# A change to a kernel

A Trainium2 kernel in Tile. Each change is traced through the code before it is run; then its result is given, and at the end why.

## The inputs

From the reference program:

~~~python
D_MODEL = 1024
BATCH = 1
SEQ = 256
DEPTH = 2
N_HEADS = 16
HEAD_DIM = D_MODEL // N_HEADS
ROPE_DIM = HEAD_DIM // 4
ROPE_THETA = 500000.0
ATTN_SCALE = HEAD_DIM ** -0.5
DILATED_PAIRS = ((128, 1), (512, 4), (2048, 16))
N_DIL = len(DILATED_PAIRS)
BAND_BLOCK = 128
MOBA_BLOCK = 256
MOBA_TOPK = 3
MOBA_QCHUNK = 128
D_FF = 2816
CONV_WIDTH = 3
RMS_EPS = 1e-6
N_LAYERS_A = (DEPTH + 1) // 2
N_LAYERS_B = DEPTH // 2
kernel_name = "hybrid_dilated_moba_convffn"
_drawn_inputs = setup_inputs
def setup_inputs(seed: int = 0) -> dict:
    key = jax.random.key(seed)
    ks = jax.random.split(key, 16)
    hd_all = N_HEADS * HEAD_DIM
    def w(k, shape, fan_in):
        return jax.random.normal(k, shape, jnp.float32) * fan_in ** -0.5
    def gain(k, shape):
        return 1.0 + 0.1 * jax.random.normal(k, shape, jnp.float32)
    return {
        'x': jax.random.normal(ks[0], (BATCH, SEQ, D_MODEL), jnp.float32),
        'attn_norm': gain(ks[1], (DEPTH, D_MODEL)),
        'a_w_qkv': w(ks[2], (N_LAYERS_A, D_MODEL, 3 * N_DIL * hd_all), D_MODEL),
        'a_q_norm': gain(ks[3], (N_LAYERS_A, N_DIL, HEAD_DIM)),
        'a_k_norm': gain(ks[4], (N_LAYERS_A, N_DIL, HEAD_DIM)),
        'a_w_o': w(ks[5], (N_LAYERS_A, hd_all, D_MODEL), hd_all),
        'b_w_qkv': w(ks[6], (N_LAYERS_B, D_MODEL, 3 * hd_all), D_MODEL),
        'b_q_norm': gain(ks[7], (N_LAYERS_B, HEAD_DIM)),
        'b_k_norm': gain(ks[8], (N_LAYERS_B, HEAD_DIM)),
        'b_w_o': w(ks[9], (N_LAYERS_B, hd_all, D_MODEL), hd_all),
        'ffn_norm': gain(ks[10], (DEPTH, D_MODEL)),
        'ffn_w_up': w(ks[11], (DEPTH, D_MODEL, 2 * D_FF), D_MODEL),
        'ffn_conv_w': w(ks[12], (DEPTH, CONV_WIDTH, 2 * D_FF), CONV_WIDTH),
        'ffn_conv_b': 0.01 * jax.random.normal(ks[13], (DEPTH, 2 * D_FF), jnp.float32),
        'ffn_w_down': w(ks[14], (DEPTH, D_FF, D_MODEL), D_FF),
    }
def setup_inputs(seed=0):
    import zlib
    import numpy as np
    out = dict(_drawn_inputs(seed))
    spreads = {}
    factors = {'a_q_norm': 2.836,
     'a_k_norm': 2.823,
     'b_q_norm': 3.488,
     'b_k_norm': 3.897,
     'ffn_conv_b': 5.261}
    for name, (base, spread) in spreads.items():
        noise = np.random.default_rng([zlib.crc32(name.encode()), seed]).standard_normal(out[name].shape)
        drawn = base * np.exp(spread * noise) if base else spread * noise
        out[name] = __import__('jax').numpy.asarray(drawn.astype(out[name].dtype))
    for name, factor in factors.items():
        out[name] = (out[name] * factor).astype(out[name].dtype)
    return out
~~~

## The kernel

This version passes the check below. Parts that the changes do not touch are left out, as marked.

~~~python
from contextlib import ExitStack
import numpy as np
import concourse.bass as bass
import concourse.tile as tile
from concourse import mybir
from concourse.masks import make_identity
from concourse._compat import with_exitstack
F32 = mybir.dt.float32
F32R = mybir.dt.float32r
I32 = mybir.dt.int32
AF = mybir.ActivationFunctionType
ALU = mybir.AluOpType
AX = mybir.AxisListType
P = 128
D = 1024
S = 256
NH = 16
HD = 64
NG = 3
DFF = 2816
NFB = DFF // P
PK = 8 + 128 + 128 + 2 * 8 * NFB
EPS = 1e-6
HS = 4
SW = HS * HD
NSEC = NH // HS
NEG = -1.0e30
PAIRS = ((128, 1), (512, 4), (2048, 16))
RAW, WB, QB, TB, AHEAD = 6, 8, 5, 5, 5
WARM, GN = 8, 16
LATE = 12
PUMPS = (0, 0, 0, 1, 1, 1, 1, 1, 1, 1, 1, 1, 1, 0, 1, 1)
PART_TURNS = 72
PART = {"step_A": 0, "step_C": 1, "step_B": 2, "step_T": 3, "transpose": 4}, {"step_A": 0, "step_C": 1}
PLANS = (19, 19), (19, 19), (16, 24)
EARLY_TURNS = (39, 55, 173)
DELAYS = ((1, 2, 5), (1, 2, 6)), ((0, 0, 5), (4, 6, 10)), ((0, 0, 6), (5, 7, 11)), ((0, 2, 2), (1, 2, 2))
LATER = (0, 1), (2, 3)
C_TURN = (39, 35, 33)
V_TURN = {3: (0, 2), 1: (0, 3)}
OUT_UNITS = ((0, 0), (0, 1), (1, 0), (1, 1), (0, 2), (1, 2), (0, 3), (1, 3))
OUT_ORDER = (((1, (0, 0), (0, 1)), (1, (1, 0), (1, 1), (0, 2)), (2, (0, 3)), (0, (1, 2)), (1, (0, 4)), (0, (0, 5)), (0, (0, 6)),
              (0, (0, 7)), (0, (1, 3)), (1, (1, 4)), (0, (1, 5)), (1, (1, 6)), (0, (1, 7))),
             ((1, (0, 0)), (1, (0, 1)), (1, (0, 2)), (1, (0, 3)), (1, (1, 0)), (1, (1, 1)), (1, (1, 2)), (1, (0, 4)), (1, (0, 5)), (1, (0, 6)),
              (1, (0, 7)), (1, (1, 3)), (1, (1, 4)), (0, (1, 5)), (1, (1, 6)), (0, (1, 7))))
def r32(ap):
    return ap.bitcast(F32)
class Stream:
    def __init__(self, nc, pool, srcs):
        self.nc, self.pool, self.srcs = nc, pool, srcs
        self.raw, self.parts = [], []
        self.taken = self.free = self.done = 0
        self.gone = set()
    def load(self, n=RAW):
        while len(self.raw) < min(len(self.srcs), self.done + n):
            src = self.srcs[len(self.raw)]
            t = self.pool.tile(list(src.shape), F32, name="raw", bufs=RAW)
            if len(src.shape) > 3 and src.shape[2] > 1:
                for i in range(src.shape[1]):
                    self.nc.sync.dma_start(t[:, i], src[:, i])
            else:
                self.nc.sync.dma_start(t, src)
            self.raw.append(t)
    def half(self, k):
        i, h = divmod(k, 2)
        raw = self.raw[i]
        if h == 0:
            self.parts.append([self.pool.tile(list(raw.shape), F32R, name=n, bufs=WB) for n in ("whi", "wlo")])
# ... lines 69 to 78 left out
    def start(self, n=1):
        for _ in range(n):
            if len(self.parts) < min(len(self.srcs), self.free + WB):
                raw = self.raw[len(self.parts)]
                hi = self.pool.tile(list(raw.shape), F32R, name="whi", bufs=WB)
                lo = self.pool.tile(list(raw.shape), F32R, name="wlo", bufs=WB)
                self.nc.scalar.activation(hi, raw, AF.Copy)
                self.parts.append((hi, lo))
    def finish(self, n=WB, end=None):
        while self.done < (len(self.parts) if end is None else end) and n > 0:
            n -= 1
            hi, lo = self.parts[self.done]
            self.nc.vector.tensor_sub(lo, self.raw[self.done], r32(hi))
            self.done += 1
            self.load()
    def pump(self, n=1):
        self.start(n)
        self.finish()
    def take(self, n):
        while len(self.parts) < self.taken + n:
            k = len(self.parts)
            self.pump()
            assert len(self.parts) > k
        self.taken += n
        self.finish(self.taken - self.done)
        return [(i, *self.parts[i]) for i in range(self.taken - n, self.taken)]
    def release(self, *units):
        self.gone.update(u[0] for u in units)
        while self.free in self.gone:
            self.free += 1
@with_exitstack
def trunk_kernel(ctx, tc, x, a_w_qkv, a_w_o, b_w_qkv, b_w_o, ffn_norm, ffn_w_up, ffn_w_down, pack, mask_a, mask_b,
                 x_t, out):
    nc = tc.nc
    cp = ctx.enter_context(tc.tile_pool(name="cp", bufs=1))
    wp = ctx.enter_context(tc.tile_pool(name="wp", bufs=1))
    bp = ctx.enter_context(tc.tile_pool(name="bp", bufs=1))
    sp = ctx.enter_context(tc.tile_pool(name="sp", bufs=1))
    ps = ctx.enter_context(tc.tile_pool(name="ps", bufs=1, space=bass.MemoryType.PSUM))
    ctx.enter_context(tc.manual_schedule())
    def qkv_cols(w, k0, nk, c0, n, stride):
        row = w.shape[1]
        return bass.AP(tensor=w.tensor, offset=w.offset + k0 * P * row + c0,
                       ap=[[row, P], [P * row, nk], [stride, n], [1, SW]])
    def qkv_units(w, ng):
        h3 = ng * NH * HD
        for sec in range(NSEC):
            opening = ng == 3 and sec == 0
            if opening:
                yield from (bass.AP(tensor=w.tensor, offset=w.offset + k * P * w.shape[1],
# ... lines 129 to 139 left out
    def out_units(w):
        wv = w.rearrange("(k p) n -> p k n", p=P)
        for n, u in OUT_UNITS:
            yield wv[:, 2 * u:2 * u + 2, n * 512:(n + 1) * 512]
    NPAIR = NFB // 2
    NT = 3
    def downs_after(f, j, e):
        bs = (2 * f - 4, 2 * f - 3)
        if not e or f not in range(2, NPAIR - NT + 2):
            return ()
        return bs[j:j + 1] if f > 2 else bs if j else ()
# ... lines 151 to 163 left out
    ws = Stream(nc, wp, [u for l, (q, ng, o) in enumerate(((a_w_qkv[0], NG, a_w_o[0]), (b_w_qkv[0], 1, b_w_o[0])))
                         for it in (qkv_units(q, ng), out_units(o), ffn_units(l)) for u in it])
    now = [0]
    first, pre, mid, post = {}, {}, {}, {}
    def at(table, dt, fn, *args):
        table.setdefault(now[0] + dt, []).append((fn, args))
    def turn(fn, pump=2, crowded=False, hold=False):
        t = now[0]
        end = ws.done if hold else len(ws.parts) if t >= LATE else None
        n = min(pump, 1 if len(ws.parts) - ws.taken >= AHEAD else 2)
        if not crowded:
            ws.start(n)
        if t - 1 in EARLY_TURNS:
            ws.finish()
        for f, a in first.pop(t, ()):
            f(*a)
        ws.finish(1, end)
        for f, a in pre.pop(t, ()):
            f(*a)
        if crowded:
            ws.start(n)
        ws.finish(end=end)
        if fn is not None:
            fn()
        if t in EARLY_TURNS:
            ws.start(2)
        late = post.pop(t, [])
        part = PART[t >= PART_TURNS]
        late.sort(key=lambda fa: part.get(fa[0].__name__, len(part)))
        for f, a in late:
            f(*a)
        for f, a in post.pop(t, ()):
            f(*a)
        now[0] += 1
    xg = cp.tile([P, GN + 2 * D], F32, name="xr")
    gn = xg[:, 0:GN].rearrange("p (l k) -> p l k", l=2)
    xr = xg[:, GN:].rearrange("p (c n) -> p c n", c=2)
    x_T = xg[:, GN:].rearrange("p (k t) -> p k t", t=S)
    def warm_table(func):
        nc.scalar.activation(sp.tile([P, 1], F32, name="wt", bufs=1), ones, func)
    def gain_row(l):
        g = bp.tile([P, D], F32, name="kT", bufs=QB)
        nc.gpsimd.dma_start(g, ffn_norm[l:l + 1, :].to_broadcast([P, D]))
        return g
    def load_T(k, nk):
        cols = slice(GN + k * S if k else 0, GN + (k + nk) * S)
        nc.sync.dma_start(xg[:, cols], x_t[:, cols])
    load_T(0, 1)
    plain = bp.tile([P, 512], F32, name="qk", bufs=5)
    nc.vector.memset(plain[:, 0:P], 1.0)
    warm = ps.tile([P, 512], F32, name="S", bufs=4)
    for i in range(WARM):
        nc.tensor.matmul(warm[:, 0:P], plain[:, 0:P], plain[:, 0:P], start=True, stop=True)
    draft = bp.tile([P, 512], F32, name="qk", bufs=5)[:, 0:P]
    make_identity(nc, draft)
    ident_r = cp.tile([P, P], F32R, name="ident")
    nc.vector.tensor_copy(ident_r, draft)
    ident = r32(ident_r)
    ones = cp.tile([P, 1], F32, name="ones")
    nc.gpsimd.memset(ones, 1.0)
    mhalf = cp.tile([P, 2 * HS], F32, name="mhalf")
# ... lines 225 to 229 left out
    pk = bp.tile([P, 768], F32, name="pT", bufs=4)
    nc.sync.dma_start(pk[:, 0:264], pack[:, 0:264])
    taps = cp.tile([P, PK - 264], F32, name="taps")
    mA = bp.tile([P, 768], F32, name="mask", bufs=1)
# ... lines 234 to 237 left out
    CG = cp.tile([P, 2, 4, 2, 16], F32, name="CG")
    SG = cp.tile([P, 2, 4, 2, 16], F32, name="SG")
    gqk = cp.tile([P, 4], F32, name="gqk")
    def gain_tables(l, eng):
        tab, m0, m1 = ((tabs[0], 0, 6), (tabs[1], 6, 8))[l]
        for c in range(2):
            n = m1 - m0
            g = gbf[:, m0:m1]
            o = CG[:, c].rearrange("p g j d -> p (g j) d")[:, m0:m1]
            eng.tensor_mul(o, tab[:, c, 0:1, :].to_broadcast([P, n, 16]), g)
            o = SG[:, c].rearrange("p g j d -> p (g j) d")[:, m0:m1]
            eng.tensor_mul(o[:, :, 0:8], tab[:, c, 1:2, 0:8].to_broadcast([P, n, 8]), g[:, :, 8:16])
            eng.tensor_mul(o[:, :, 8:16], tab[:, c, 1:2, 8:16].to_broadcast([P, n, 8]), g[:, :, 0:8])
    def key_gains():
        nc.gpsimd.tensor_mul(gqk, gcol[:, 0, :], gcol[:, 1, :])
        nc.gpsimd.tensor_scalar(gqk, gqk, HD ** -0.5, None, op0=ALU.mult)
        nc.gpsimd.memset(gqk[0:16, :], HD ** -0.5)
        nc.gpsimd.memset(gqk[64:80, :], HD ** -0.5)
    def rsqrt_pool(ssq, scale, eps, keep=None, eng=nc.gpsimd):
        n = ssq.shape[-1]
        v = sp.tile([P, 2 * HS], F32, name="rs_v", bufs=2)[:, 0:n]
        eng.tensor_scalar(v, ssq, scale, eps, op0=ALU.mult, op1=ALU.add)
        y = sp.tile([P, 2 * HS], F32, name="rs_y", bufs=4)[:, 0:n] if keep is None else keep
        nc.gpsimd.tensor_tensor(y, v, mhalf[:, 0:n], op=ALU.pow)
        return y
    class Norm:
        def __init__(self, dst, c):
            self.dst, self.c = dst, c
            self.acc = sp.tile([P, 2], F32, name="nacc", bufs=2)
        def square(self, h):
            junk = sp.tile([P, 512], F32, name="sq", bufs=2)
            nc.scalar.activation(junk, xr[:, self.c, h * 512:(h + 1) * 512], AF.Square,
                                 accum_out=self.acc[:, h:h + 1])
        def flip(self, src, name="acc", bufs=3):
            t = ps.tile([P, 512], F32, name=name, bufs=bufs)
            for k in range(4):
                nc.tensor.transpose(t[:, k * P:(k + 1) * P], src[:, k * P:(k + 1) * P], ident)
            return t
    class FullNorm(Norm):
        def __init__(self, dst, c, gain):
            super().__init__(dst, c)
            self.gain = gain
        def scale(self):
            ssq = sp.tile([P, 1], F32, name="rn_s", bufs=4)
            nc.gpsimd.tensor_add(ssq, self.acc[:, 0:1], self.acc[:, 1:2])
            r = rsqrt_pool(ssq, 1.0 / D, EPS, sp.tile([P, 1], F32, name="rn_r", bufs=4))
            self.xn = []
            if self.c:
                ws.finish(1)
            for h in range(2):
                xn = bp.tile([P, 512], F32, name="qk", bufs=5)
                sl = slice(h * 512, (h + 1) * 512)
                nc.vector.scalar_tensor_tensor(xn, xr[:, self.c, sl], r, self.gain[:, sl], op0=ALU.mult, op1=ALU.mult)
                self.xn.append(xn)
        def transpose(self, h):
            split_T(self.dst, h * 4, 4, self.c, self.flip(self.xn[h]))
    class LateNorm(Norm):
        def __init__(self, dst, c, gain):
            super().__init__(dst, c)
            self.gain = gain
        def scale(self):
            self.ssq = sp.tile([P, 1], F32, name="rn_s", bufs=4)
            nc.gpsimd.tensor_add(self.ssq, self.acc[:, 0:1], self.acc[:, 1:2])
            self.offset()
            self.factor()
        def offset(self):
            self.eps = sp.tile([P, 1], F32, name="rn_e", bufs=4)
            nc.gpsimd.tensor_scalar(self.eps, self.ssq, EPS / D, EPS * EPS, op0=ALU.mult, op1=ALU.add)
        def factor(self):
            self.r = rsqrt_pool(self.ssq, 1.0 / D, EPS, sp.tile([P, 1], F32, name="rn_r", bufs=4))
        def transpose(self, h):
            xg = bp.tile([P, 512], F32, name="qk", bufs=5)
            t = self.flip(xr[:, self.c, h * 512:(h + 1) * 512], "S", 4)
            g = self.gain[:, h * 4:h * 4 + 4, None].to_broadcast([P, 4, P])
            nc.vector.tensor_mul(xg.rearrange("p (k t) -> p k t", t=P), t.rearrange("p (k t) -> p k t", t=P), g)
            split_T(self.dst, h * 4, 4, self.c, xg)
    class FirstNorm:
        def __init__(self, dst, gain):
            self.dst, self.gain, self.sq = dst, gain, []
            self.ssq, self.e = (sp.tile([P, 2], F32, name=n, bufs=1) for n in ("rn_s2", "rn_e2"))
        def split(self, k):
            hi, lo, g = self.dst[:, k, 0], self.dst[:, k, 1], self.gain[:, k:k + 1]
            nc.scalar.activation(hi, x_T[:, k], AF.Copy, scale=g)
            nc.vector.scalar_tensor_tensor(lo, x_T[:, k], g, r32(hi), op0=ALU.mult, op1=ALU.subtract)
        def square(self, k):
            sq = bp.tile([P, 2, S], F32, name="qk", bufs=5)
            nc.scalar.activation(sq, x_T[:, k:k + 2], AF.Square)
            self.sq.append(sq)
            if k % 4:
                a, b = self.sq[-2:]
                nc.vector.tensor_add(a, a, b)
                if k == 6:
                    nc.vector.tensor_add(self.sq[0], self.sq[0], a)
        def fold(self):
            nc.vector.tensor_add(self.sq[0][:, 0], self.sq[0][:, 0], self.sq[0][:, 1])
        def sums(self):
            acc = ps.tile([P, 512], F32, name="S", bufs=4)
            for c in range(2):
                nc.tensor.matmul(acc[:, c:c + 1], self.sq[0][:, 0, c * P:(c + 1) * P], ones, start=True, stop=True)
            nc.scalar.activation(self.ssq, acc[:, 0:2], AF.Copy)
            nc.gpsimd.tensor_scalar(self.e, self.ssq, EPS / D, EPS * EPS, op0=ALU.mult, op1=ALU.add)
        def factors(self):
            self.rt = rsqrt_pool(self.ssq, 1.0 / D, EPS, sp.tile([P, 2], F32, name="rn_r2", bufs=1))
        def of(self, c):
            return FirstChunk(self, c)
    class FirstChunk:
        def __init__(self, both, c):
            self.both, self.c = both, c
            self.eps = both.e[:, c:c + 1]
        @property
        def r(self):
            return self.both.rt[:, self.c:self.c + 1]
    def split_T(dst, k0, nk, c, src_ps, spread=False, parts="hl"):
        if spread:
            d = dst[:, k0:k0 + nk].rearrange("p k j (i a c) -> p j c k a i", a=2, c=2)[:, :, c]
            hi, lo = d[:, 0], d[:, 1]
            s = src_ps[:, 0:nk * P].rearrange("p (k a i) -> p k a i", a=2, i=64)
        else:
            cs = slice(c * P, (c + 1) * P)
            hi, lo = dst[:, k0:k0 + nk, 0, cs], dst[:, k0:k0 + nk, 1, cs]
            s = src_ps[:, 0:nk * P].rearrange("p (k t) -> p k t", t=P)
# ... lines 359 to 362 left out
    def new_T():
        return cp.tile([P, 8, 2, S], F32R, name="xT", bufs=2)
    def new_acc():
        return ps.tile([P, 512], F32, name="acc", bufs=3)
    def mm3(acc, T, k, c, hi, lo, first, last):
        cs = slice(c * P, (c + 1) * P)
        nc.tensor.matmul(acc, T[:, k, 0, cs], hi, start=first, stop=False)
        nc.tensor.matmul(acc, T[:, k, 1, cs], hi, start=False, stop=False)
        nc.tensor.matmul(acc, T[:, k, 0, cs], lo, start=False, stop=last)
    def attention(xT, norms, ng, g0, mask):
        dil = ng == 3
        moff = 3 * P if dil else P
        aT = new_T()
        def product(done, bank=None):
            box = {}
            def part(c, u):
                def go():
                    if c == 0:
                        box[u] = ws.take(2)
                    if u == 0:
                        box["acc", c] = new_acc() if bank is None or c else ps.tile([P, 512], F32, name=bank, bufs=4)
                    for i, (_, hi, lo) in enumerate(box[u]):
                        if i == 1:
                            for f, a in mid.pop(now[0], ()):
                                f(*a)
                        for kk in range(2):
                            k = (u + i) * 2 + kk
                            mm3(box["acc", c], xT, k, c, hi[:, kk].rearrange("p j n -> p (j n)"),
                                lo[:, kk].rearrange("p j n -> p (j n)"), k == 0, k == 7)
                    if c == 1:
                        ws.release(*box[u])
                    if u == 2:
                        done(c, box["acc", c])
                return go
            for c in range(2):
                for u in (0, 2):
                    yield part(c, u)
        def opening(dones):
            accs = []
            def part(k):
                def go():
                    if k == 0:
                        accs.extend([new_acc(), new_acc()] if g == 0 else
                                    [new_acc(), ps.tile([P, 512], F32, name="O", bufs=1)] for g in range(2))
                    unit, = ws.take(1)
                    for g in range(2):
                        if g == 1:
                            for f, a in mid.pop(now[0], ()):
                                f(*a)
                        hi, lo = (w[:, g].rearrange("p j n -> p (j n)") for w in unit[1:])
                        for i, w in ((0, hi), (1, hi), (0, lo)):
                            for c in range(2):
                                nc.tensor.matmul(accs[g][c], xT[:, k, i, c * P:(c + 1) * P], w,
                                                 start=(k == 0 and i == 0 and w is hi), stop=(k == 7 and w is lo))
                    ws.release(unit)
                    if k == 7:
                        for g in range(2):
                            for c in range(2):
                                dones[g](c, accs[g][c], LATER[g][c])
                return go
            for k in range(8):
                yield part(k)
        def qk_block(sec, g, res, rq):
            res.append(None)
            def done(c, acc, late=None):
                qk = bp.tile([P, 512], F32, name="qk", bufs=5)
                if late is None:
                    squares(acc, c, qk)
                nc.scalar.activation(qk, acc, AF.Copy)
                if late is not None:
                    at(post, late, squares, qk, c, qk)
            def squares(src, c, qk):
                sq = sp.tile([P, 512], F32, name="sq", bufs=2)
                nc.scalar.activation(sq, src, AF.Square)
                at(first, 1, head_sums, c, qk, sq)
            def head_sums(c, qk, sq):
                ssq = sp.tile([P, 8], F32, name="qssq", bufs=2)
                nc.vector.tensor_reduce(ssq, sq.rearrange("p (h d) -> p h d", d=HD), axis=AX.X, op=ALU.add)
                t4 = qk.rearrange("p (j h d) -> p j h d", j=2, d=HD)
                ra = sp.tile([P, 2, HS, 16], F32, name="ra", bufs=1)
                rb = sp.tile([P, 2, HS, 16], F32, name="rb", bufs=1)
                cg = CG[:, c, g0 + g]
                sg = SG[:, c, g0 + g]
                nc.vector.tensor_mul(ra, t4[:, :, :, 0:16], cg[:, :, None, :].to_broadcast([P, 2, HS, 16]))
                rs = rsqrt_pool(ssq, 1.0 / HD, norms[c].eps, eng=nc.vector)
                for lo_, hi_ in ((0, 8), (8, 0)):
                    nc.vector.tensor_mul(rb[:, :, :, lo_:lo_ + 8], t4[:, :, :, hi_:hi_ + 8],
                                         sg[:, :, None, lo_:lo_ + 8].to_broadcast([P, 2, HS, 8]))
                nc.vector.tensor_add(t4[:, :, :, 0:16], ra, rb)
                at(first, 1, factors, c, qk, rs)
            def factors(c, qk, rs):
                h0 = 0 if dil else HS
                if not dil:
                    rq[c] = rs
                t3 = qk.rearrange("p (h d) -> p h d", d=HD)[:, h0:]
                nc.vector.tensor_mul(t3, t3, rs[:, h0:, None].to_broadcast([P, 8 - h0, HD]))
                if dil and sec and (sec < NSEC - 1 or g < 2):
                    at(post, 0, move, c, qk)
                else:
                    at(post, 2 if dil and sec == 0 else 1, transpose, c, qk, ident)
            def move(c, qk):
                moved = bp.tile([P, 512], F32R, name="qk", bufs=5)
                nc.gpsimd.dma_start(r32(moved), qk)
                at(post, 3, transpose, c, moved, ident_r)
            def transpose(c, qk, one):
                if c == 0:
                    if dil and g > 0:
                        res[g] = [bp.tile([P, 2, 2, P], F32R, name="t0", bufs=TB) for _ in range(2)]
                    elif dil:
                        res[g] = [bp.tile([P, 2, 2, S], F32R, name="kT", bufs=QB) for _ in range(2)]
                    else:
                        res[g] = (bp.tile([P, 2, 2, P], F32R, name="t0", bufs=TB),
                                  bp.tile([P, 2, 2, P], F32R, name="t0", bufs=TB),
                                  bp.tile([P, 2, 2, S], F32R, name="kT", bufs=QB))
                tp = ps.tile([P, 512], F32, name="S", bufs=4) if dil and (sec == 0 and g < 2 or sec == NSEC - 1 and g == c == 1) else new_acc()
                for i in range(4):
                    to = tp[:, i * P:(i + 1) * P]
                    nc.tensor.transpose(to if one is ident else to.bitcast(F32R), qk[:, i * P:(i + 1) * P], one)
                q = tp[:, 0:2 * P].rearrange("p (r t) -> p r t", r=2)
                k = tp[:, 2 * P:4 * P].rearrange("p (r t) -> p r t", r=2)
                gk = gqk[:, g0 + g:g0 + g + 1]
                cs = slice(c * P, (c + 1) * P)
                copies, subs = [], []
                def plain(t0):
                    copies.extend(((r32(t0[:, 0]), q, 1.0), (r32(t0[:, 1]), k, gk)))
                def split(hi, lo, src, scale):
                    copies.append((hi, src, 1.0 if scale is None else scale))
                    subs.append((hi, lo, src, scale))
                if dil and g > 0:
                    plain(res[g][c])
                elif dil:
                    qT, kT = res[g]
                    split(kT[:, :, 0, cs], kT[:, :, 1, cs], k, gk)
# ... lines 496 to 503 left out
                for o, src, scale in copies:
                    nc.scalar.activation(o, src, AF.Copy, scale=scale)
                at(first, 1, second_parts, subs)
            def second_parts(subs):
                for hi, lo, src, scale in subs:
                    if scale is None:
                        nc.vector.tensor_sub(lo, src, r32(hi))
                    else:
                        nc.vector.scalar_tensor_tensor(lo, src, scale, r32(hi), op0=ALU.mult, op1=ALU.subtract)
            return done
        def new_v():
            return bp.tile([P, 2, SW], F32, name="v2", bufs=5)
        def v_first(res):
            def done(c, acc):
                rt = norms[c].r
                t = res[c][1] if res[c] else new_v()
                res[c] = [bp.tile([P, SW], F32, name="v1", bufs=4), t]
                nc.scalar.activation(res[c][0], acc[:, 0:SW], AF.Copy, scale=rt)
                for a in range(2):
                    r = slice(a * 64, (a + 1) * 64)
                    nc.scalar.activation(t[r, a], acc[r, SW:2 * SW], AF.Copy, scale=rt[r])
            yield from product(done)
        def v_last(both):
            def done(c, acc):
                rt = norms[c].r
                if not dil:
                    t = new_v()
                    nc.scalar.activation(t, acc.rearrange("p (s n) -> p s n", s=2), AF.Copy, scale=rt)
                for i, res in enumerate(both):
                    if not dil:
                        res[c] = [t[:, i]]
                        continue
                    if not res[c]:
                        res[c] = [None, new_v()]
                    t = res[c][1]
                    for a in range(2):
                        r = slice(a * 64, (a + 1) * 64)
                        nc.scalar.activation(t[64 - a * 64:128 - a * 64, a], acc[r, i * SW:(i + 1) * SW], AF.Copy,
                                             scale=rt[r])
            yield from product(done)
        O, weights, starts, box_of = {}, {}, [], {}
        def step_A(sec, c, heads, qkT, v, rq):
            n = 3 * P if dil else (c + 1) * P
            cs = slice(c * P, (c + 1) * P)
            banks = [ps.tile([P, 512], F32, name="S", bufs=4) for _ in range(len(heads) if dil else 2)]
            place = [(banks[i], 0) if dil else (banks[i % 2], i // 2 * n) for i in range(len(heads))]
            todo = [(s2, o, slice(h % 2 * HD, h % 2 * HD + HD), h // 2) for (s2, o), h in zip(place, heads)]
            pairs = [todo[i:i + 2] for i in range(0, len(heads), 2)]
            for two in pairs:
                if not dil and c == 0:
                    t0 = qkT[0][0]
                    for s2, o, rows, pr in two:
# ... lines 556 to 563 left out
            for two in pairs if dil else ():
                for a in range(2):
                    r = slice(a * 64, (a + 1) * 64)
                    for j in range(2):
                        t = qkT[1 + (a + j) % 2][c]
                        for s2, o, rows, pr in two:
                            oj = o + S + j * 64
                            nc.tensor.matmul(s2[r, oj:oj + 64], r32(t[rows, 0, pr, r]), r32(t[rows, 1, pr, r]),
                                             start=True, stop=True)
            if dil:
                sm, st = [], []
                de, dr, dt = DELAYS[sec][c]
                moved = [] if sec < NSEC - 1 else None
                for i in (0, 2):
                    if de == 0:
                        step_E(c, heads, rq, place, n, slice(i, i + 2), sm, st)
                    else:
                        at(pre if i and sec < NSEC - 1 else first, de, step_E, c, heads, rq, place, n, slice(i, i + 2), sm, st)
                if de == 0:
                    ws.finish(2)
                if dr == 0:
                    step_R(heads, sm, st, n, moved)
                elif sec == 1:
                    at(post, dr - 1, at, first, 1, step_R, heads, sm, st, n, moved)
                else:
                    at(first, dr, step_R, heads, sm, st, n, moved)
                at(post, dt, step_T, sec, c, heads, v, sm, n, moved)
                return
            end = sec == NSEC - 1
            d0, d1 = (0, 1) if end else (0, 2) if sec == 1 else (1, 2)
            steps = [(d, slice(i, i + k), [], []) for d, i, k in (((d0, 0, 2), (d1, 2, 2)) if c else ((0, 0, 4),))]
            for d, hs, sm, st in steps:
                if sec in (1, 2) and c == 0:
                    step_E(c, heads, rq, place, n, slice(0, HS), sm, st)
                else:
                    at(first, d + 1, step_E, c, heads[hs], rq, place[hs], n, slice(0, len(heads[hs])), sm, st)
                at(post, d + (3 if end else 2), step_T, sec, c, heads[hs], v, sm, n, None)
            for d, hs, sm, st in steps:
                if sec == 1 and c == 0:
                    at(post, d + 1, at, first, 1, step_R, heads[hs], sm, st, n, None)
                    continue
                mine = first.setdefault(now[0] + d + 2, [])
                mine.insert(len(mine) if end else 0, (step_R, (heads[hs], sm, st, n, None)))
        def step_B(*args):
            step_A(*args)
        def step_E(c, heads, rq, place, n, part, sm, st):
            if not st:
                st.extend(sp.tile([P, 4], F32, name=t, bufs=2) for t in ("den", "mx", "nbias"))
            den, mx, nb_ = st
            t = bp.tile([P, 768], F32, name="sm", bufs=2)
            these = range(len(heads))[part]
            sm.extend(t[:, i * n:(i + 1) * n] for i in range(len(these)))
            box_of[id(sm[-1])] = t
            for i in these:
                s2, o = place[i]
                nc.vector.tensor_tensor_reduce(
                    out=sm[i], in0=s2[:, o:o + n], in1=mask[:, c * moff:c * moff + n],
                    op0=ALU.add, op1=ALU.max, scale=1.0, scalar=-3.0e38, accum_out=mx[:, i:i + 1])
            if dil:
                nc.vector.tensor_scalar_mul(nb_[:, part], mx[:, part], -1.0)
            else:
                f = rq[c][:, heads[these[0]]:heads[these[-1]] + 1]
                nc.vector.scalar_tensor_tensor(nb_[:, part], mx[:, part], -1.0, f, op0=ALU.mult, op1=ALU.mult)
            for i in these:
                nc.scalar.activation(sm[i], sm[i], AF.Exp, bias=nb_[:, i:i + 1],
                                     scale=1.0 if dil else rq[c][:, heads[i]:heads[i] + 1], accum_out=den[:, i:i + 1])
        def step_R(heads, sm, st, n, moved):
            den = st[0]
            rd = sp.tile([P, 4], F32, name="rd", bufs=2)
            nc.vector.reciprocal(rd[:, 0:len(heads)], den[:, 0:len(heads)])
            for i in range(len(heads)):
                nc.vector.tensor_scalar(sm[i], sm[i], rd[:, i:i + 1], None, op0=ALU.mult)
            if moved is not None:
                at(post, 0, step_M, sm, n, moved)
        def step_M(sm, n, moved):
            for i in range(0, len(sm), 2):
                t = bp.tile([P, 768], F32R, name="pL", bufs=2)
                moved.extend(t[:, j * n:(j + 1) * n] for j in range(2))
                nc.gpsimd.dma_start(r32(t), box_of[id(sm[i + 1])])
        def step_T(sec, c, heads, v, sm, n, moved):
            src, one = (sm, ident) if moved is None else (moved, ident_r)
            tot = n * len(heads)
            Tp = [ps.tile([P, 512], F32, name="S", bufs=4) for _ in range((tot + 511) // 512)]
            for b in range(tot // P):
                o = b % 4 * P
                i = b * P % n
                to = Tp[b // 4][:, o:o + P]
                nc.tensor.transpose(to if moved is None else to.bitcast(F32R), src[b * P // n][:, i:i + P], one)
            early = heads[-1] == HS - 1 and (sec == NSEC - 1 and not c if dil else sec != 2 and c)
            at(first if early else pre, 1, step_V, sec, c, heads, v, Tp, tot, early)
        def step_V(sec, c, heads, v, Tp, tot, early):
            pT = [bp.tile([P, 768], F32, name="pT", bufs=4) for _ in range((tot + 767) // 768)]
            cuts = sorted({*range(0, tot, 512), *range(0, tot, 768)}) + [tot]
            for o, e in zip(cuts, cuts[1:]):
                nc.scalar.activation(pT[o // 768][:, o % 768:o % 768 + e - o], Tp[o // 512][:, o % 512:o % 512 + e - o], AF.Copy)
            whole = sec < NSEC - 1 or not dil
            key = sec if whole else (sec, c)
            held = weights.pop(key, []) + [(c, heads, pT, v)]
            if heads[-1] < HS - 1 and whole or whole and c == 0:
                weights[key] = held
            else:
                at(post, starts[sec] + C_TURN[sec] - now[0] if whole and dil else 0 if early else 1, step_C, sec, held)
        def step_C(sec, held):
            for c, heads, pT, v in held:
                if heads[0] == 0:
                    both = c and O.get((sec, 0)) is not None and held[0][0] == 0
                    O[sec, c] = O[sec, 0] if both else ps.tile([P, 2, S], F32, name="O", bufs=1)
                nblk = 3 if dil else c + 1
                for i in range(0, len(heads), 2):
                    blocks = [(b, slice(0, P), v[b][0]) for b in range(2 if dil else nblk)]
                    if dil:
                        blocks[1:1] = [(2, slice(a * 64, a * 64 + 64), v[c][1][:, a]) for a in range(2)]
                    for n, (b, q, vb) in enumerate(blocks):
                        for j, h in enumerate(heads[i:i + 2]):
                            o, p = h // 2 * P, ((i + j) * nblk + b) * P % 768
                            t = pT[((i + j) * nblk + b) * P // 768]
                            nc.tensor.matmul(O[sec, c][j * HD:(j + 1) * HD, c, o + q.start:o + q.stop],
                                             vb[:, h * HD:(h + 1) * HD], t[:, p + q.start:p + q.stop],
                                             start=(n == 0), stop=(n == len(blocks) - 1))
                if heads[-1] == HS - 1:
                    args = aT, sec * 2, 2, c, O[sec, c][:, c], dil
                    if dil and sec == NSEC - 1 and not c:
                        at(first, 1, split_T, *args, "h")
                        at(post, 2, split_T, *args, "l")
                    elif dil:
                        at(first, 1, split_T, *args)
                    else:
                        soon = first.setdefault(now[0] + 1, [])
                        soon.insert(len(soon) if sec == 1 else c, (split_T, (*args, "h")))
                        at(first if sec == NSEC - 1 else post, (2, 3, 2, 1)[sec], split_T, *args, "l")
        if dil:
            plan, odd, begin = ([(s, c, (0, 1, 2, 3)) for c, s in enumerate(p)] for p in PLANS)
            last = [(13, 0, (0, 1, 2, 3)), (16, 1, (0, 1, 2, 3))]
        else:
            begin, odd, plan, last = ([(s, 0, (0, 1, 2, 3)), (s + d, 1, (0, 1, 2, 3))] for s, d in ((8, 0), (5, 2), (8, 0), (7, 3)))
        pumps = PUMPS if dil else (2, 0, 0, 2, 1, 2)
        vs = [[None, None] for _ in range(NSEC)]
        for sec in range(NSEC):
            qk, v, rq = [], vs[sec], {}
            starts.append(now[0])
            for s, c, heads in last if sec == NSEC - 1 else begin if sec == 0 else odd if sec % 2 else plan:
                at(post, s, step_B if dil and c and sec in (1, 2) else step_A, sec, c, heads, qk, v, rq)
            dones = [qk_block(sec, g, qk, rq) for g in range(ng)]
            if dil and sec == 0:
                gens = [opening(dones), product(dones[2], "S")]
            else:
                gens = [product(d) for d in dones]
            gens += [v_first(v)] if dil else []
            gens += [v_last(vs[sec // 2 * 2:sec // 2 * 2 + 2])] if sec in V_TURN[ng] else []
            fns = [fn for gen in gens for fn in gen]
            if sec == 0:
                fns[0:5] = [fns[i] for i in (range(5) if dil else (0, 1, 4, 2, 3))]
            for i, fn in enumerate(fns):
                turn(fn, pumps[i] if sec == 0 and i < len(pumps) else 2, dil and sec == NSEC - 1 and i > 12)
        return aT
    def out_proj(l, aT, dst):
# ... lines 720 to 722 left out
        def piece(*idx):
            def go():
                for c, i in idx:
# ... lines 726 to 729 left out
                    if u == 0:
                        acc[c, n] = ps.tile([P, 512], F32, name="S" if c and n else "acc", bufs=4 if c and n else 3)
# ... lines 732 to 745 left out
            return go
        for pump, *idx in OUT_ORDER[l]:
            turn(piece(*idx), pump, l == 0, idx[-1] == (1, 7))
        at(mid, 1, norms[1].transpose, 0)
        at(post, 1, norms[1].transpose, 1)
    def ffn(xT, l, end):
# ... lines 752 to 754 left out
        st0 = [{"acc": ps.tile([P, 512], F32, name="S", bufs=4)} for _ in range(2)]
        box = {}
        def first_up(c, i):
            def go():
# ... lines 759 to 762 left out
                for k in range(4 * i, 4 * i + 4):
                    if k % 4 == 2:
                        for f, a in mid.pop(now[0], ()):
                            f(*a)
                    _, hi, lo = box[i][k // 2 % 2]
# ... lines 768 to 771 left out
                if i == 1:
                    u = bp.tile([P, 512], F32, name="qk", bufs=5)
# ... lines 774 to 776 left out
        def flip(c, u):
            for j in range(2):
                for e in range(2):
                    o = e * S + c * P
                    nc.tensor.transpose(st0[j]["acc"][:, o:o + P], u[:, j * S + e * P:j * S + e * P + P], ident)
            if c == 1:
                for j in range(2):
                    st0[j]["t"] = bp.tile([P, 512], F32, name="qk", bufs=5)
                    at(pre, 1 + 2 * j, conv, 0, j, st0[j])
        banks = [0]
        def up_bank():
            banks[0] += 1
            return ps.tile([P, 512], F32, name="O", bufs=1) if banks[0] % 4 == 2 else new_acc()
        def wide(acc, hi, ks):
            for k in ks:
                nc.tensor.matmul(acc, hi[:, k], xT[:, k].rearrange("p j t -> p (j t)"),
                                 start=(k == 0), stop=(k == 7 and ks[0] == 1))
        def up(f, j, e, st):
            def go():
                unit, = ws.take(1)
                if e == 0:
                    st["t"] = bp.tile([P, 512], F32, name="qk", bufs=5)
                    st["acc"] = bp.tile([P, 768], F32, name="sm", bufs=2)[:, 0:512]
# ... lines 800 to 805 left out
                for k in range(8):
                    nc.tensor.matmul(acc[:, S:2 * S], lo[:, k], xT[:, k, 0], start=False, stop=(k == 7 and e == 0))
                if e == 1:
                    wide(acc, hi, range(1, 8))
                ws.release(unit)
                at(first, 1, join, e, acc, st)
                if e == 1:
                    at(first if f == NPAIR - 1 and j else pre, 1, conv, f, j, st)
            return go
        def join(e, acc, st):
            small = bp.tile([P, 768], F32, name="pT", bufs=4)[:, 0:S]
            nc.scalar.activation(small, acc[:, S:2 * S], AF.Copy)
            nc.vector.tensor_add(st["acc"][:, e * S:(e + 1) * S], acc[:, 0:S], small)
        def conv(f, j, st):
# ... lines 820 to 829 left out
            if j == 0:
                at(first, 1, nc.scalar.activation, t, t, AF.Silu)
                acts[f] = t
            else:
                g = acts[f]
                nc.vector.tensor_mul(g, g, t)
                acts[f] = bp.tile([P, 2, 512], F32R, name="kT", bufs=QB)
                at(first, 1, parts_of, acts[f], g)
        def parts_of(ah, g):
            nc.scalar.activation(ah[:, 0], g, AF.Copy)
            at(first, 1, nc.vector.tensor_sub, ah[:, 1], g, r32(ah[:, 0]))
        PAUSE = (1, 1, 1, NFB - 3)
        def down(b, c, ns=(0, 1), piece=None):
            f, e = divmod(b, 2)
            cs = slice(e * S + c * P, e * S + (c + 1) * P)
            if not dacc:
                dacc.extend([ps.tile([P, 512], F32, name="S", bufs=4) for _ in range(2)] for _ in range(2))
            if b not in dw:
                dw[b] = ws.take(1)[0]
            _, hi, lo = dw[b]
            pieces = [(dacc[c][n], slice(n * 512, (n + 1) * 512), b == 0, b == NFB - 1 or (l, c, n, b) == PAUSE) for n in ns]
            for o, sl, start, stop in [piece] if piece else pieces:
                nc.tensor.matmul(o, acts[f][:, 0, cs], hi[:, sl], start=start, stop=False)
                nc.tensor.matmul(o, acts[f][:, 1, cs], hi[:, sl], start=False, stop=False)
                nc.tensor.matmul(o, acts[f][:, 0, cs], lo[:, sl], start=False, stop=stop)
            if c == 1 and ns and ns[-1] == 1:
                ws.release(dw[b])
        def downs(b):
            def go():
                for c in range(2):
                    down(b, c)
            return go
# ... lines 862 to 872 left out
        def tail(c, bs, ns):
            def go():
                for b in bs:
                    down(b, c, ns)
                if bs[-1] == NFB - 1:
                    for n in ns:
                        end(c, n, dacc[c][n])
            return go
        def rest_of(n):
            sl = slice(n * 512, (n + 1) * 512)
            nc.vector.tensor_add(xr[:, 1, sl], dacc[1][n], xr[:, 1, sl])
        def last(bs, n):
            def go():
                for c0, o in ((n * 512, ps.tile([P, 512], F32, name="O", bufs=1)), (n * 512 + S, new_acc())):
                    for b in bs:
                        down(b, 1, (), (o[:, 0:S], slice(c0, c0 + S), b == bs[0], b == bs[-1]))
                    end(1, n, o[:, 0:S], c0)
                ws.release(*(dw[b] for b in bs))
            return go
        for pump, c, b, *ns in ((1, 0, 0, 0, 1), (1, 0, 2, 0, 1), (0, 1, 0, 0, 1), (2, 0, 4, 0), (1, 0, 4, 1),
                                (0, 1, 2, 0, 1), (0, 1, 4, 0), (0, 1, 4, 1)):
            if l == 1 and c == 1 and ns == [1]:
                turn(last(rest[b:b + 2], 1))
            else:
                turn(tail(c, rest[b:b + 2], ns), pump)
            if l == 1 and c == 1 and b == 2:
                rest_of(1)
    xT = new_T()
    norm = FirstNorm(xT, gn[:, 0])
    norms = [norm.of(c) for c in range(2)]
    def ready(n):
        for h in range(2):
            n.transpose(h)
    nc.scalar.activation(sp.tile([P, 512], F32, name="sq", bufs=2)[:, 0:P], ident, AF.Copy)
    for k in range(8):
        norm.split(k)
        ws.half(2 * k)
        ws.half(2 * k + 1)
        if k > 2 and k % 2:
            norm.square(k - 3)
    norm.square(6)
# ... lines 914 to 922 left out
    mB = bp.tile([P, 768], F32, name="mask", bufs=1)
# ... lines 924 to 930 left out
    def end0(c, n, acc):
        sl = xr[:, c, n * 512:(n + 1) * 512]
        nc.vector.tensor_add(sl, acc, sl)
        norms2[c].square(n)
        if n == 1:
            norms2[c].scale()
            if c == 0:
                at(post, 1, ready, norms2[0])
    ffn(xT, 0, end0)
    at(first, 2, ready, norms2[1])
    at(post, 2, warm_table, AF.Exp)
    aT = attention(xT2, norms2, 1, 3, mB)
    xT = new_T()
    out_proj(1, aT, xT)
    def end1(c, n, acc, c0=None):
        c0 = n * 512 if c0 is None else c0
        sl = slice(c0, c0 + acc.shape[-1])
        nc.vector.tensor_add(xr[:, c, sl], acc, xr[:, c, sl])
        nc.sync.dma_start(out[0, c * P:(c + 1) * P, sl], xr[:, c, sl])
    ffn(xT, 1, end1)
_INS = ["x", "a_w_qkv", "a_w_o", "b_w_qkv", "b_w_o", "ffn_norm", "ffn_w_up", "ffn_w_down"]
def _transposed(x, norm):
    return np.concatenate([_gains(norm), x[0][_classes()].reshape(S, 8, P).transpose(2, 1, 0).reshape(P, 8 * S)], 1)
def _gains(norm):
    return norm.reshape(-1, P).T
def _rope():
    f = np.float32
    inv = f(500000.0) ** (-np.arange(0, 16, 2, dtype=f) / f(16))
    ang = np.arange(S, dtype=f)[:, None] * inv.astype(f)[None, :]
    cos, sin = np.cos(ang).astype(f), np.sin(ang).astype(f)
    return np.stack([np.concatenate([cos, cos], 1), np.concatenate([-sin, sin], 1)], 1)
def _pack(a_q_norm, a_k_norm, b_q_norm, b_k_norm, ffn_conv_w, ffn_conv_b):
    g = np.stack([np.concatenate([a_q_norm[0], b_q_norm]), np.concatenate([a_k_norm[0], b_k_norm])])
    col = np.tile(g.transpose(2, 0, 1).reshape(HD, 8), (2, 1))
    rope = _rope().reshape(S, 32)
    tab = [r.reshape(2, P, 32).transpose(1, 0, 2).reshape(P, 64) for r in (rope[_classes()], rope)]
    rows = np.broadcast_to(g[:, :, 0:16].transpose(1, 0, 2).reshape(1, 128), (P, 128))
    taps = np.concatenate([ffn_conv_w, ffn_conv_b[:, None]], 1).reshape(2, 4 * 2 * NFB, P)
    return np.concatenate([col, *tab, rows, taps[0].T, taps[1].T], 1)
def _classes():
    return np.concatenate([np.arange(r, S, 4) for r in (0, 2, 1, 3)])
def _constants():
# ... lines 973 to 979 left out
    for c in range(2):
        q = o[c * P:(c + 1) * P]
        mask_a.append(ms[0][q][:, o])
        A, B = q[:64], q[64:]
# ... lines 984 to 988 left out
def kernel(**inputs):
# ... lines 990 to 992 left out
    arrays, args = {}, []
# ... lines 994 to 996 left out
    for name in _INS + list(more):
        a = np.ascontiguousarray(more[name] if name in more else inputs[name])
        arrays[f"in_{name}_dram"] = a
        args.append(nc.dram_tensor(f"in_{name}_dram", a.shape, mybir.dt.from_np(a.dtype), kind="ExternalInput").ap())
    args.append(nc.dram_tensor("out_0_dram", (1, S, D), F32, kind="ExternalOutput").ap())
# ... lines 1002 to 1006 left out
~~~

## The check

Each version is built for the chip and then run in the instruction-level simulator with its race detector on. The run must end, and the outputs must be finite and agree with the reference within bounds. A version can fail by a data race, a semaphore race, a deadlock, NaN or inf, wrong values, a read of memory that it has not written, or a refusal by the build. The simulator fills memory that was never written with NaN and refuses most reads of bytes that still belong to an earlier tile. Tile gives a tile its slot at its first write; tiles of one tag take their slots in the order in which the code first writes them, while other ready work may be reordered; a deadlock over slots is found when the kernel is built.

## Change 1, to the kernel above

~~~diff
--- before.py
+++ after.py
@@ -34,12 +34,12 @@
 PART = {"step_A": 0, "step_C": 1, "step_B": 2, "step_T": 3, "transpose": 4}, {"step_A": 0, "step_C": 1}
 PLANS = (19, 19), (19, 19), (16, 24)
 EARLY_TURNS = (39, 55, 173)
-DELAYS = ((1, 2, 5), (1, 2, 6)), ((0, 0, 5), (4, 6, 10)), ((0, 0, 6), (5, 7, 11)), ((0, 2, 2), (1, 2, 2))
+DELAYS = ((1, 2, 5), (1, 2, 6)), ((0, 0, 5), (4, 6, 10)), ((0, 0, 6), (5, 7, 11)), ((0, 0, 1), (1, 2, 2))
 LATER = (0, 1), (2, 3)
-C_TURN = (39, 35, 33)
+C_TURN = (39, 35, 35, 19)
 V_TURN = {3: (0, 2), 1: (0, 3)}
 OUT_UNITS = ((0, 0), (0, 1), (1, 0), (1, 1), (0, 2), (1, 2), (0, 3), (1, 3))
-OUT_ORDER = (((1, (0, 0), (0, 1)), (1, (1, 0), (1, 1), (0, 2)), (2, (0, 3)), (0, (1, 2)), (1, (0, 4)), (0, (0, 5)), (0, (0, 6)),
+OUT_ORDER = (((1, (0, 0), (0, 1), (1, 0)), (1, (1, 1), (0, 2)), (2, (0, 3)), (0, (1, 2)), (1, (0, 4)), (0, (0, 5)), (0, (0, 6)),
               (0, (0, 7)), (0, (1, 3)), (1, (1, 4)), (0, (1, 5)), (1, (1, 6)), (0, (1, 7))),
              ((1, (0, 0)), (1, (0, 1)), (1, (0, 2)), (1, (0, 3)), (1, (1, 0)), (1, (1, 1)), (1, (1, 2)), (1, (0, 4)), (1, (0, 5)), (1, (0, 6)),
               (1, (0, 7)), (1, (1, 3)), (1, (1, 4)), (0, (1, 5)), (1, (1, 6)), (0, (1, 7))))
@@ -656,13 +656,12 @@
             cuts = sorted({*range(0, tot, 512), *range(0, tot, 768)}) + [tot]
             for o, e in zip(cuts, cuts[1:]):
                 nc.scalar.activation(pT[o // 768][:, o % 768:o % 768 + e - o], Tp[o // 512][:, o % 512:o % 512 + e - o], AF.Copy)
-            whole = sec < NSEC - 1 or not dil
-            key = sec if whole else (sec, c)
+            key = sec
             held = weights.pop(key, []) + [(c, heads, pT, v)]
-            if heads[-1] < HS - 1 and whole or whole and c == 0:
+            if heads[-1] < HS - 1 or c == 0:
                 weights[key] = held
             else:
-                at(post, starts[sec] + C_TURN[sec] - now[0] if whole and dil else 0 if early else 1, step_C, sec, held)
+                at(post, starts[sec] + C_TURN[sec] - now[0] if dil else 0 if early else 1, step_C, sec, held)
         def step_C(sec, held):
             for c, heads, pT, v in held:
                 if heads[0] == 0:
@@ -682,18 +681,15 @@
                                              start=(n == 0), stop=(n == len(blocks) - 1))
                 if heads[-1] == HS - 1:
                     args = aT, sec * 2, 2, c, O[sec, c][:, c], dil
-                    if dil and sec == NSEC - 1 and not c:
-                        at(first, 1, split_T, *args, "h")
-                        at(post, 2, split_T, *args, "l")
-                    elif dil:
-                        at(first, 1, split_T, *args)
+                    if dil:
+                        at(first, 2 if sec == NSEC - 2 else 1, split_T, *args)
                     else:
                         soon = first.setdefault(now[0] + 1, [])
                         soon.insert(len(soon) if sec == 1 else c, (split_T, (*args, "h")))
                         at(first if sec == NSEC - 1 else post, (2, 3, 2, 1)[sec], split_T, *args, "l")
         if dil:
             plan, odd, begin = ([(s, c, (0, 1, 2, 3)) for c, s in enumerate(p)] for p in PLANS)
-            last = [(13, 0, (0, 1, 2, 3)), (16, 1, (0, 1, 2, 3))]
+            last = [(15, 0, (0, 1, 2, 3)), (15, 1, (0, 1, 2, 3))]
         else:
             begin, odd, plan, last = ([(s, 0, (0, 1, 2, 3)), (s + d, 1, (0, 1, 2, 3))] for s, d in ((8, 0), (5, 2), (8, 0), (7, 3)))
         pumps = PUMPS if dil else (2, 0, 0, 2, 1, 2)
@@ -702,7 +698,7 @@
             qk, v, rq = [], vs[sec], {}
             starts.append(now[0])
             for s, c, heads in last if sec == NSEC - 1 else begin if sec == 0 else odd if sec % 2 else plan:
-                at(post, s, step_B if dil and c and sec in (1, 2) else step_A, sec, c, heads, qk, v, rq)
+                at(post, s, step_B if dil and c and sec else step_A, sec, c, heads, qk, v, rq)
             dones = [qk_block(sec, g, qk, rq) for g in range(ng)]
             if dil and sec == 0:
                 gens = [opening(dones), product(dones[2], "S")]
~~~

### Trace

1. The hunks, in the diff's order.
 - `DELAYS[3][0]` goes from (0, 2, 2) to (0, 0, 1). It times step_E, step_R and step_T of section 3, chunk 0 (tags "sm", "S", "rd").
 - `C_TURN` goes from (39, 35, 33) to (39, 35, 35, 19). It times step_C of section 2 and now also of section 3 (tags "O", "pT").
 - `OUT_ORDER[0]` moves piece (1, 0) from the second turn of out_proj to the first (tag "acc", reads of aT).
 - step_V drops `whole`. Key and turn of step_C are now uniform, so section 3 collects both chunks.
 - step_C: split_T of dilated sections comes at `first` +1, or +2 for section 2. The "h"/"l" split for section 3 goes.
 - `last` goes from (13, 16) to (15, 15), so both score steps of section 3 share one turn.
 - Section 3, chunk 1 is queued as `step_B` instead of `step_A`, which affects only the sort of `late`.

2. Turn numbers. With ng = 3, section 0 has opening 8 + product 4 + v_first 4 + v_last 4 = 20 turns. Section 1 has 12 + 4 = 16, section 2 has 12 + 4 + 4 = 20 and section 3 has 16. So `starts` = 0, 20, 36, 56 and out_proj begins at turn 72. Both score steps of section 3 run in post of turn 56 + 15 = 71. Since 71 < `PART_TURNS`, the order there is step_A (0), step_C (1), step_B (2).

3. Are the operands of step_B ready at turn 71? The last is group 2, chunk 1. Its product ends at i = 11, turn 67. head_sums comes at first 68, factors at first 69, and transpose at post 70 through `at(post, 2 if dil and sec == 0 else 1, transpose, ...)`. second_parts follows at first 71. Groups 0 and 1 end earlier: the moved group 1, chunk 1 goes done 63, factors 65, transpose 68. All are written before post 71, so this closes.

4. Section 2's step_C. Chunk 0 has A at 55, T at 61 and V at 62. Chunk 1 has T at 66 and V at 67. step_C comes at 36 + 35 = 71. It holds 2 + 2 = 4 "pT" tiles, exactly `bufs=4`. The next pT tiles come from step_V of section 3 at turn 73 or later, after that step_C. The count closes.

5. The "O" bank (bufs=1). Section 2 writes it at post 71, and split_T reads it at first 73. Section 3 step_V of chunk 0 would be at first 73, and of chunk 1 at pre 74. There step_C is set to 56 + 19 - 74 = 1 turn on, post 75. Its O tile comes after the reads at 73, so this closes.

6. out_proj reads of aT. `OUT_UNITS` gives unit u the rows k = 2u, 2u+1, hence section u. New turns: 72 has (0,0),(0,1),(1,0); 73 has (1,1),(0,2); 74 has (0,3); 75 has (1,2); 76 has (0,4); 77 has (0,5); 78 has (0,6). Piece (0,4) needs section 2, split at first 73. Piece (0,6) needs section 3, split at first 76. Both writes precede their reads. The three "acc" tiles are chunk 0/n 0, chunk 1/n 0 and chunk 0/n 1, the bufs=3 of the tag. v_first copies its acc within turn 71. The body of piece is partly left out, but its printed allocation line gives these tags.

7. "S" at turn 71. step_A of chunk 0 takes `ps.tile(... name="S", bufs=4) for _ in range(len(heads) if dil else 2)`, four tiles, the whole tag. `de == 0` calls step_E at once for slices 0:2 and 2:4, so DVE reads all four. step_B then writes four more S tiles in the freed slots. Are those read before S is wanted again? Their reader is step_E of chunk 1, with DELAYS[3][1] = (1, 2, 2), queued by `at(pre if i and sec < NSEC - 1 else first, de, ...)` at first of turn 72. Chunk 0's step_T is at post of turn 72. In code order the reader comes first, so S alone would be fine.

8. What does step_E of chunk 1 need at first 72? It runs twice, and each call writes a new `t = bp.tile([P, 768], F32, name="sm", bufs=2)`. The tag has two slots. Chunk 0 filled both at turn 71, with heads 0,1 in one and heads 2,3 in the other. When are they released?

9. Readers of chunk 0's sm tiles. Exp and step_R run at turn 71, since `dr == 0`. For section 3 `moved = [] if sec < NSEC - 1 else None` gives None, so no step_M copies them into pL. step_T therefore takes `src, one = (sm, ident)`, and its PE transposes read the sm tiles directly. It is queued by `at(post, dt, step_T, ...)` with dt = 1: post of turn 72. turn() pops `first` before `fn` and before `post`, so chunk 1's two sm tiles are first written before the code has traced chunk 0's last reads of both slots.

10. Could other ready work be moved ahead and dissolve this? step_T of chunk 0 has tot = 4 * 384 = 1536, so it needs three S tiles. All four S slots belong to step_B's scores, and their only reader is `nc.vector.tensor_tensor_reduce(out=sm[i], in0=s2[...]...)` in step_E of chunk 1. That instruction writes the new sm tile, whose slot waits for step_T. Hence sm waits for the transposes, the transposes wait for an S slot, and the S slots wait for the reduce that needs sm. No order of the queues breaks the ring.

11. Comparison with the earlier timing: chunk 0 had A at 69 and T at 71, and chunk 1 had A at 72 and E at 73, so T came before both the new S and the new sm tiles. Sections 1 and 2 share a turn for A and B, but there step_M copies sm to pL in the same turn's second post pass, and chunk 1's E comes 4 or 5 turns later. Section 3 has neither. The count of two sm slots thus agrees with the passing code and fails only here.

12. Remaining places. The key change in step_V collects chunk 0 then chunk 1, and step_C takes `O[sec, 0]` for chunk 1, as sections 0 to 2 do. Small tags "den", "mx", "nbias" have bufs=2 for the two chunks, with chunk 0's den read at 71. No new operand type or engine appears.

13. Weighing. Operand readiness, pT, O, acc and aT order close. The sm/S ring of steps 8 to 10 depends only on slot counts and code order, so it holds on every schedule and is met before any value is compared. The expected failure is a slot deadlock found as the kernel is built.

Verdict before the run: it deadlocks (chance of passing: 3 in 100).

### Result

The version deadlocked.

~~~text
DeadlockException: Deadlock detected!
Tile sm_3020 (needed by I-3021, InstCustomDveAnt from kernel.py::619) is waiting for a slot of tag 'sm' (without tag= or offset=, a tile's tag is its name) of pool 'bp' (bufs=2); all of that tag's slots are held by sm_2918, sm_2924.
Tile raw_3087 (needed by I-3088, InstDMACopy from kernel.py::62) is waiting for a slot of tag 'raw' (without tag= or offset=, a tile's tag is its name) of pool 'wp' (bufs=6); all of that tag's slots are held by raw_2779, raw_2782, raw_2815, raw_2838, raw_2931, raw_2935.
Tile S_3055 (needed by I-3058, InstMatmult from kernel.py::651) is waiting for a slot of tag 'S' (without tag= or offset=, a tile's tag is its name) of pool 'ps' (bufs=4); all of that tag's slots are held by S_2977, S_2978, S_2979, S_2980.
If the tiles on a line above must be live at the same time, raise bufs= for their tag or give some of them another tag.
  line 998, in kernel: with tile.TileContext(nc) as tc:
~~~

## Trying a fix

Steps 8 to 10 found it: the reduce at line 619 waits for sm_3020 while sm_2918 and sm_2924 await step_T, whose S_3055 (line 651) awaits S_2977 to S_2980. The raw line likely follows. Section 3 needs step_M's copy to free "sm" before the transposes.

~~~diff
--- before.py
+++ after.py
@@ -35,5 +35,5 @@
 PLANS = (19, 19), (19, 19), (16, 24)
 EARLY_TURNS = (39, 55, 173)
-DELAYS = ((1, 2, 5), (1, 2, 6)), ((0, 0, 5), (4, 6, 10)), ((0, 0, 6), (5, 7, 11)), ((0, 0, 1), (1, 2, 2))
+DELAYS = ((1, 2, 5), (1, 2, 6)), ((0, 0, 5), (4, 6, 10)), ((0, 0, 6), (5, 7, 11)), ((0, 0, 1), (1, 2, 3))
 LATER = (0, 1), (2, 3)
 C_TURN = (39, 35, 35, 19)
@@ -574,5 +574,5 @@
                 sm, st = [], []
                 de, dr, dt = DELAYS[sec][c]
-                moved = [] if sec < NSEC - 1 else None
+                moved = []
                 for i in (0, 2):
                     if de == 0:
~~~

step_M copies chunk 0 into both pL slots in turn 71, so chunk 1's step_E gets sm at 72 and frees S for step_T. Chunk 1 is copied at post 73, so its step_T moves to 74, step_V to pre 75 and step_C stays at post 75, before out_proj reads section 3 at 78. The new DMAs could expose a race, or the deadlock may have hidden a later fault; success is still more likely. Chance of passing: 77 in 100.

The patched version passed the check.

The run confirms that the two hunks together remove the ring in the check; neither was run alone, and the patched version was not run on a chip. The patch cures the fault. Both scores still share turn 71, and every value that the change set stays. It costs DMA copies through "pL" for both chunks and one turn on chunk 1's `step_T`, now at 74. The printed code shows no second place to mend.

## Why change 1 failed

The deciding rule comes from the message: a tag's tile waits while all its slots are held. Until the change, chunk 0's `step_T` stood in the code before chunk 1's `step_A` and `step_E`, so section 3 could do without a copy: the transposes had given the "sm" slots back, and had their own "S" slots, before either tag was wanted again.

On a chip. The build stops while the instructions are being ordered, so no program exists and nothing reaches a chip.

The trace in hindsight. Steps 8 to 10 decided it, and hold: the two "sm" slots, the tiles of chunk 0 that `step_T` had yet to read, and the ring through "S".

Step 6 leaned on the partly left-out `piece`, and steps 7 and 10 on the partly left-out body of `step_A`, though the allocation lines are printed. The failing result settles the ring only. The pass of the patched version supports the closings on "O", "acc" and `aT`, whose turns it keeps. The "raw" line was not foreseen.

Step 11 already held the cure: it names `step_M` as what sections 1 and 2 have. The copy alone would not have been enough. Chunk 1's `step_M` is queued at `first` of turn 73, behind a `step_T` already queued for that turn's `post`, and that `step_T` would have found `moved` empty. Hence the later delay.

To carry over. When two stages that share small tags are moved so that the newer one's first writes stand in the code before the older one's last reads, list for each tag the last reader of every held tile in code order, and check whether that reader itself needs a slot of a second tag that the newer stage gives back only after it gets the first. Check also whether a copy step such as `step_M`, which frees the slots by copying their tiles elsewhere, exists in the section being moved, and, where one is added, that its reader is queued after it.
